# A change to a kernel

A Trainium2 kernel in Tile. Each change is traced through the code before it is run; then its result is given, and at the end why.

## The inputs

From the reference program:

~~~python
D_MODEL = 1024
BATCH = 1
SEQ = 512
DEPTH = 2
CTX_LEN = 256
GRID_W = 64
D_FF = 2816
N_MOD = 9
EPS = 1e-6
ROPE_BASE = 10000.0
Q_BLOCK = 128
MLA_HEADS = 8
MLA_NOPE = 64
MLA_ROPE = 32
MLA_V = 64
MLA_Q_LORA = 384
MLA_KV_LORA = 256
CONV_CH = 512
CONV_WIDTH = 31
HEAD_DIM = 64
GQA_HEADS = 8
GQA_KV_HEADS = 2
NA_HEADS = 8
WIN_H = 8
WIN_W = 16
EVEN_KV_COLS = MLA_KV_LORA + MLA_ROPE
EVEN_CONV_OFF = EVEN_KV_COLS + MLA_Q_LORA
EVEN_COLS = EVEN_CONV_OFF + 2 * CONV_CH
GQA_KV_W = GQA_KV_HEADS * HEAD_DIM
GQA_Q_W = GQA_HEADS * HEAD_DIM
NA_W = NA_HEADS * HEAD_DIM
ODD_KV_COLS = 2 * GQA_KV_W + 2 * NA_W
ODD_COLS = ODD_KV_COLS + GQA_Q_W + NA_W
MIX_OUT = MLA_HEADS * MLA_V + CONV_CH
kernel_name = "hybrid_conv_mla_gqa_natten_dit_block"
_drawn_inputs = setup_inputs
def setup_inputs(seed: int = 0) -> dict:
    key = jax.random.key(seed)
    k_x, k_c, k_ctx, k_cc, k_layers = jax.random.split(key, 5)
    inputs = {
        "x": jax.random.normal(k_x, (BATCH, SEQ, D_MODEL), jnp.float32),
        "c": jax.random.normal(k_c, (BATCH, D_MODEL), jnp.float32),
        "ctx": jax.random.normal(k_ctx, (BATCH, CTX_LEN, D_MODEL), jnp.float32),
        "c_ctx": jax.random.normal(k_cc, (D_MODEL,), jnp.float32),
    }
    layer_keys = jax.random.split(k_layers, DEPTH)
    for i in range(DEPTH):
        inputs.update(_layer_params(layer_keys[i], i))
    return inputs
def setup_inputs(seed=0):
    import zlib
    import numpy as np
    out = dict(_drawn_inputs(seed))
    spreads = {}
    factors = {'ctx': 3.265,
     'l0_mod_b': 3.49,
     'l0_ffn1_norm': 8.0,
     'l0_mix_norm': 8.0,
     'l0_mla_q_norm': 8.0,
     'l0_mla_w_uq': 3.418,
     'l0_mla_kv_norm': 8.0,
     'l0_mla_q_gain': 8.0,
     'l0_mla_k_gain': 8.0,
     'l0_conv_glu_b': 29.136,
     'l0_conv_dw_b': 30.141,
     'l0_conv_ln_g': 41.557,
     'l0_conv_ln_b': 38.529,
     'l0_ffn2_norm': 8.0,
     'l1_mod_b': 4.047,
     'l1_ffn1_norm': 8.0,
     'l1_mix_norm': 8.0,
     'l1_gqa_q_gain': 26.163,
     'l1_gqa_k_gain': 8.0,
     'l1_na_q_gain': 8.0,
     'l1_na_k_gain': 8.0,
     'l1_na_rpb': 57.869,
     'l1_ffn2_norm': 31.92}
    for name, (base, spread) in spreads.items():
        noise = np.random.default_rng([zlib.crc32(name.encode()), seed]).standard_normal(out[name].shape)
        drawn = base * np.exp(spread * noise) if base else spread * noise
        out[name] = __import__('jax').numpy.asarray(drawn.astype(out[name].dtype))
    for name, factor in factors.items():
        out[name] = (out[name] * factor).astype(out[name].dtype)
    return out
~~~

## The kernel

This version passes the check below. Parts that the changes do not touch are left out, as marked.

~~~python
from contextlib import ExitStack
import numpy as np
import concourse.bass as bass
import concourse.tile as tile
from concourse import mybir
F32 = mybir.dt.float32
F32R = mybir.dt.float32r
I32 = mybir.dt.int32
AF = mybir.ActivationFunctionType
ALU = mybir.AluOpType
AX = mybir.AxisListType
D = 1024
DFF = 2816
NF = DFF // 128
NL = 512
NC = 256
NT = NL + NC
EPS = 1e-6
CHUNKS = (8, 7, 7)
AREA = 1544
AREA_A = 1536
AREA_D = 1626
AREA_E = 1566
YW = NL + NC + 45
CW = NL + NC + 15
C1 = NL + 15
MLA_SCALE = 96.0 ** -0.5
HD_SCALE = 64.0 ** -0.5
NEG = -1.0e30
# ... lines 30 to 39 stand in the diff
QN_E = lambda nc: nc.vector
PRE = ()
PRE1 = ()
NKE = lambda nc: nc.vector
OORD = (0, 1, 4, 2, 5, 3, 6, 7)
OSP1 = ((6, 4), (6, 7), (7, 2))
GS = 0
GT = 5
QTV = True
ROPE_E = lambda nc, i: nc.vector
LR, LT, LV = 2, 4, 7
ORD = "SLTXRHMUVB"
HD = 0
FIRST = 98
NLATE = 2
D0 = 4
RBD = 4
RBW = 1
EVQ = ((1, 3), (1, 2, 3, 4, 5), (1, 3))
NS0 = (0, 0, 1, 1)
EVB = (1, 1)
NQA = ()
BA = 1
SPLIT = (1, 1, 2, 4)
QUART = (3, 4, 6, 7)
QUART6 = (2, 4, 5, 6)
_COLS = {}
def _cols():
    if _COLS:
        return _COLS
    off = 0
    for name, n in (
        ("modb0", 72), ("nrm0", 24), ("selv", 2), ("modb1", 72), ("nrm1", 24), ("sel", 8),
        ("kvg", 2), ("qg", 3), ("gq96", 1), ("gk96", 1), ("glub", 8), ("dw", 124), ("dwb", 4),
        ("lng", 4), ("lnb", 4), ("gkr", 32), ("gqr", 32),
        ("gqq", 64), ("gqk", 64),
        ("ident", 128),
    ):
        _COLS[name] = (off, n)
        off += n
    _COLS["_n"] = (off, 0)
    return _COLS
class Kern:
    def __init__(self, tc, es, ins, out, dbg=None):
# ... lines 84 to 101 left out
        self.st = pool("st", 8)
# ... lines 103 to 107 left out
        cols = _cols()
        self.sT = self.cbt()[:, 0:256].rearrange("p (k n) -> p k n", n=32)
        nc.sync.dma_start(self.sT, ins["cT"])
        nc.scalar.activation(self.sT, self.sT, AF.Silu)
        self.small = const.tile([128, cols["_n"][0]], F32, name="small")
        self.small0 = const.tile([128, FIRST], F32, name="small0")
        nc.scalar.dma_start(self.small0, ins["small"][:, :FIRST])
        self.sl = pool("sl", 1)
        self.rb = const.tile([128, NT], F32, name="rb")
        self.acc = const.tile([128, NT], F32, name="acc")
# ... lines 118 to 127 left out
        self.nagq = const.tile([128, 64], F32, name="nagq")
        self.evflip = 0
    def col(self, name):
        o, n = _cols()[name]
        return self.small0[:, o:o + n] if o < FIRST else self.small[:, o:o + n]
# ... lines 133 to 138 left out
    def rows(self, tags, w, n=8, per=2):
        if isinstance(tags, str):
            tags = [tags + str(i) for i in range(4)]
        ts = [self.area(t) for t in tags[:(n + per - 1) // per]]
        return [ts[i // per][:, (i % per) * w:(i % per + 1) * w] for i in range(n)]
    def t768(self):
        return self.tmp.tile([128, CW + 1], F32, name=self.nm("t"), tag="t")[:, :NT]
    def cbt(self):
        return self.cbp.tile([128, 2048], F32, name=self.nm("cb"), tag="cb")
    def mt(self):
        return self.mr.tile([128, 1024], F32, name=self.nm("m"), tag="m")
    def stat(self, n):
        if n <= 8:
            return self.sts.tile([128, 8], F32, name=self.nm("sm"), tag="sm")[:, :n]
        return self.st.tile([128, 48], F32, name=self.nm("st"), tag="st")[:, :n]
# ... lines 154 to 162 left out
    def mm(self, out, l, r, st, sp):
        self.nc.tensor.matmul(out, l.bitcast(F32R), r.bitcast(F32R), start=st, stop=sp)
    def mmf(self, out, l, r, st, sp):
        self.nc.tensor.matmul(out, l, r, start=st, stop=sp)
# ... lines 167 to 174 left out
    def unit(self, src, n, pin=lambda i: i, r=None):
        r = self.raw(src, n) if r is None else r
        hi = self.ws.tile([128, 1024], F32R, name=self.nm("wh"), tag="wh")[:, :n]
        lo = self.ws.tile([128, 1024], F32R, name=self.nm("wl"), tag="wl")[:, :n]
        pin(self.nc.scalar.copy(hi, r))
        pin(self.nc.vector.tensor_tensor(lo, r, hi.bitcast(F32), op=ALU.subtract))
        return hi, lo
# ... lines 182 to 189 left out
    def split(self, hi, lo, src, he="act"):
        hr = hi.bitcast(F32R)
        if he == "act":
            self.nc.scalar.copy(hr, src)
        elif he == "pool":
            self.pcopy(hr, src)
        else:
            self.nc.vector.tensor_copy(hr, src)
        self.tt(lo.bitcast(F32R), src, hi, ALU.subtract)
    def rstd(self, ss, n, inv_n, mul=None, pin=lambda i: i, bits=False):
# ... lines 200 to 206 left out
        for sl, iv in inv_n:
            pin(nc.vector.tensor_scalar(sl(v), sl(ss), iv, EPS, op0=ALU.mult, op1=ALU.add))
        if bits:
            pin(nc.vector.tensor_scalar(s.bitcast(I32), v.bitcast(I32), 1, None, op0=ALU.logical_shift_right))
            pin(nc.vector.tensor_scalar(r.bitcast(I32), s.bitcast(I32), -1.0, float(0x5f3759df), op0=ALU.mult, op1=ALU.add))
# ... lines 212 to 214 left out
        for _ in range(3 if bits else 1):
            pin(nc.vector.scalar_tensor_tensor(t, r, -0.5, v, op0=ALU.mult, op1=ALU.mult))
            pin(nc.vector.tensor_tensor(t, t, r, op=ALU.mult))
            pin(nc.vector.scalar_tensor_tensor(r, t, 1.5, r, op0=ALU.add, op1=ALU.mult))
# ... lines 219 to 221 left out
    def rb_from_acc(self, inv_n, nt, t0=0):
        for f in self.rb_steps(inv_n, nt, lambda i: i, self.t768, t0):
            f()
    def rb_steps(self, inv_n, nt, pin, buf, t0=0):
# ... lines 226 to 234 left out
        def f1():
            r = self.rstd(c["ps"][:, :k], k, inv_n, None, pin, True)
            c["dg"] = buf()[:, :nt]
            pin(nc.vector.tensor_tensor(c["dg"].rearrange("p (t n) -> p t n", n=128), self.col("ident").unsqueeze(1).broadcast_to((128, k, 128)),
# ... lines 239 to 244 left out
        st = [f0, f1]
        for a in range(0, nt, 512):
            b = min(nt, a + 512)
            st += [lambda a=a, b=b: f2(a, b), lambda a=a, b=b: f3(a, b)]
        return st
    def mod_unit(self):
        nc = self.nc
        L, m = self.mq[0]
# ... lines 253 to 265 left out
        self.msb = self.t768()
        nc.vector.tensor_copy(self.msb[:, :256], self.mps[:, 0:256])
    def mod_end(self):
        L = m = 0
        msb = self.msb
        p2 = self.p1()
        for b in range(2):
            self.mmf(p2[:, b * 8:b * 8 + 8], msb[:, b * 128:(b + 1) * 128], self.col("sel"), True, True)
        o = self.mod[L][:, m * 8:(m + 1) * 8, :].rearrange("p (c b) v -> p b c v", c=4)
        mb = self.col(f"modb{L}")[:, m * 8:(m + 1) * 8].rearrange("p (c b) -> p b c", c=4)
        self.tt(o, p2[:, :16].rearrange("p (b c v) -> p b c v", b=2, c=4),
                mb.unsqueeze(3).broadcast_to((128, 2, 4, 2)), ALU.add)
    def mod_col(self, f, u):
        nc = self.nc
        pin = self.pin
# ... lines 281 to 284 left out
        m = self.t768()[:, 0:128]
        self.mcol = {**getattr(self, "mcol", {}), f: m}
        pin(nc.vector.tensor_copy(m, p[:, 0:128]))
    def mod_sel(self, f):
        nc = self.nc
        pin = self.pin
        m = self.mcol.pop(f)
        q = self.p1()[:, 0:2]
        pin(nc.tensor.matmul(q, m, self.col("selv"), start=True, stop=True))
        pin(nc.vector.tensor_scalar(self.am[:, f, :], q, self.b1[:, f:f + 1], self.col("nrm0")[:, f:f + 1], op0=ALU.add, op1=ALU.mult))
    def mod_dve(self):
        nc = self.nc
        if self.cb is None:
            self.cb = self.cbt()
            nc.sync.dma_start(self.cb, self.I["cB"])
            nc.scalar.activation(self.cb, self.cb, AF.Silu)
        L, m = self.mq[0]
        nv = self.mv(L, m)
        f = m * 8 + self.mk
        u = self.mt()
        nc.sync.dma_start(u, self.I[f"modt{L}"][f - 16 * (L == 0)])
        for v in range(nv):
            o = u
            if v < nv - 1:
                o = self.tmp.tile([128, CW + 1], F32, name=self.nm("t"), tag="t")[:, :512].bitcast(mybir.dt.bfloat16)
# ... lines 310 to 312 left out
        if self.mk == 8:
# ... lines 314 to 316 left out
            self.tt(o, o, self.col(f"modb{L}")[:, m * 8:(m + 1) * 8].unsqueeze(2).broadcast_to((128, 8, nv)), ALU.add)
# ... lines 318 to 323 left out
        while (L, m) in self.mq:
            self.mod_dve()
    def set_am(self, L, j, m):
        g = self.col(f"nrm{L}")[:, j * 8:(j + 1) * 8].unsqueeze(2).broadcast_to((128, 8, 2))
        nv = self.mv(L, m)
        self.stt(self.am[:, :, :nv], self.mod[L][:, m * 8:(m + 1) * 8, :nv], 1.0, g[:, :, :nv], ALU.add, ALU.mult)
    def segs(self, lat_only):
        return ((0, NL, 0),) if lat_only else ((0, NL, 0), (NL, NT, 1))
    def sq_acc(self, d, b, a=0, pin=lambda i: i):
# ... lines 333 to 336 left out
        else:
            t = self.t768()[:, :b - a]
            pin(self.nc.scalar.activation(t, x, AF.Square))
            self.tt(acc, acc, t, ALU.add, self.nc.gpsimd)
    def prep(self, d, lat_only, pin=None):
        for a, b, v in self.segs(lat_only):
            s = self.am[:, d, v:v + 1]
            if pin:
                hi, x = self.xh[d][:, a:b], self.xv[d][:, a:b]
                pin(self.nc.scalar.activation(hi.bitcast(F32R), x, AF.Copy, scale=s))
                pin(self.nc.vector.scalar_tensor_tensor(self.xl[d][:, a:b].bitcast(F32R), x, s, hi, op0=ALU.mult, op1=ALU.subtract))
                continue
            self.pcopy(self.xh[d][:, a:b].bitcast(F32R), self.xv[d][:, a:b], s)
            self.stt(self.xl[d][:, a:b].bitcast(F32R), self.xv[d][:, a:b], s, self.xh[d][:, a:b], ALU.mult, ALU.subtract)
    def prep_rows(self, lat_only):
        W = 514 if lat_only else 770
        self.xh = self.rows("B", W)
        self.xl = self.rows("C", W)
    def prep_shift(self, L, m, lat_only):
        W = 514 if lat_only else 770
        sh = self.mod[L][:, m * 8:(m + 1) * 8, :]
        for d in range(8):
            sd = sh[:, d, 0:1].broadcast_to((128, 2)) if lat_only else sh[:, d, :]
            self.split(self.xh[d][:, W - 2:W], self.xl[d][:, W - 2:W], sd, "dve")
    def shift_cols(self, L, m):
        xs = self.xs4.rearrange("p (k s v) -> p k s v", k=8, s=2)
        self.split(xs[:, :, 0, :], xs[:, :, 1, :], self.mod[L][:, m * 8:(m + 1) * 8, :], "dve")
    def ffn(self, win, wout, lat_only, after, mid=None, late=None, fill=(), raws=(), split=None):
        nc = self.nc
        nt = NL if lat_only else NT
# ... lines 367 to 375 left out
        rb = self.rb_steps(1.0 / D, nt, lambda i: i, self.t768)
        rb = rb[:1] + [None] * RBW + rb[1:]
        off = 0
        d0 = 8 if split is None else D0
# ... lines 380 to 389 left out
        def product(u):
# ... lines 391 to 395 left out
            if u < n_late:
                kept.append((u, w))
# ... lines 398 to 407 left out
        def head():
# ... lines 409 to 412 left out
            for u in range(2):
                kept.append((u, ws[u]))
# ... lines 415 to 432 left out
        def gate_mul(j, pin=lambda i: i):
            r = []
            for u in (2 * j, 2 * j + 1):
                r.append(self.t768())
                pin(nc.vector.tensor_tensor(r2(r[-1]), v2(pt[u]), r2(self.rb), op=ALU.mult))
            return r
        def gate(j, h, l, su=None):
            pg, pu = pt[2 * j], pt[2 * j + 1]
            w2 = self.stat(4)
            for p, o in ((pg, 0), (pu, 2)):
                if 2 * j + o // 2 < n_late:
                    nc.vector.tensor_reduce(w2[:, o:o + 2], p[:, 768:772].rearrange("p (s v) -> p v s", s=2), axis=AX.X, op=ALU.add)
# ... lines 445 to 447 left out
            for a, b, v in self.segs(lat_only):
                nc.scalar.activation(sg[:, a:b], sg[:, a:b], AF.Silu, bias=w2[:, v:v + 1])
                self.stt(up[:, a:b], up[:, a:b], w2[:, 2 + v:3 + v], sg[:, a:b], ALU.add, ALU.mult)
            self.split(h, l, up[:, :nt])
        def back(d, hh, hl, n, og):
# ... lines 453 to 460 left out
            for a, b, o in og:
                v = int(a == NL)
                self.stt(self.xv[d][:, a:b], p[:, o:o + b - a], self.hg[:, d, v:v + 1], self.xv[d][:, a:b], ALU.mult, ALU.add)
        n_late = NLATE if late else 0
        u = j = 0
        if late:
            head()
            rb = [f for f in self.rb_steps(1.0 / D, nt, self.pin, self.t768)]
            tiny = lambda u, a, b: lambda: [shift_mm(u, k) for k in range(a, b)]
            hooks = {0: fill[4:6], 1: fill[6:] + rb[:1], 2: [self.mod_end, late[2], rb[1], late[3]], 4: [tiny(0, 0, 4)], 5: [tiny(0, 4, 8)] + rb[2:4],
                     6: [tiny(1, 0, 4)] + rb[4:], 7: [tiny(1, 4, 8), lambda: su.append(gate_mul(0, self.pin))]}
# ... lines 472 to 484 left out
        for ci, n in enumerate(CHUNKS):
            hh = self.rows(self.HA, nt, n)
            hl = self.rows("E", nt, n)
# ... lines 488 to 496 left out
            for d in range(8):
                if not (last and d > 5):
                    self.bg()
                if last and d >= d0:
                    back(d, hh, hl, n, og[:1])
                    split(d, 0)
# ... lines 503 to 506 left out
            if last and d0 < 8:
                for d in range(d0, 8):
                    back(d, hh, hl, n, og[1:])
                    split(d, 1)
# ... lines 511 to 514 left out
    def mix_rows(self):
        self.hh = self.rows("B", NT)
        self.hl = self.rows("C", NT)
    def mix_h(self, L, m, segs):
        for d in range(8):
            t = self.t768()
            hh, hl = self.hh[d], self.hl[d]
            for a, b, v in segs:
                self.stt(t[:, a:b], self.xv[d][:, a:b], self.am[:, d, v:v + 1], self.rb[:, a:b], ALU.mult, ALU.mult)
            for a, b, v in segs:
                sh = self.mod[L][:, m * 8 + d, v:v + 1]
                self.nc.scalar.activation(hh[:, a:b].bitcast(F32R), t[:, a:b], AF.Identity, bias=sh)
                self.stt(hl[:, a:b].bitcast(F32R), t[:, a:b], sh, hh[:, a:b], ALU.add, ALU.subtract)
    def sweep(self, src, off, N, kper, tiles, first=None, mid=None):
# ... lines 529 to 540 left out
        for k in range(0, 8, kper):
            kn = min(kper, 8 - k)
            kept.append((k, kn, self.unit(src[:, off + k * N:off + (k + kn) * N], kn * N)))
# ... lines 544 to 550 left out
    def up_tile(self, ps, hi, lo, t, ws, c0, N):
        n = len(ws)
        ts = slice(t * 128, (t + 1) * 128)
        for k in range(n):
            wh, wl = ws[k]
            for j, (h, w) in enumerate(((hi, wh), (lo, wh), (hi, wl))):
                self.mm(ps[:, :N], h[k][:, ts], w[:, c0:c0 + N], k == 0 and j == 0, k == n - 1 and j == 2)
    def pin(self, ins):
        self.tc.keep_in_program_order(ins)
    def flow(self, items, wo, pre):
        nc = self.nc
        pin = self.pin
        st = {}
        later = []
        bias = {}
        put = []
        N = len(items)
        for i in range(N + LV):
            for o in ORD:
                if o == "B" and i + BA < N or o == "S" and i == 0:
                    for b in range(0 if o == "S" else i + BA, i + BA + (o == "B")):
                        if b not in bias:
                            bias[b] = items[b][4]() if len(items[b]) > 4 else None
# ... lines 574 to 576 left out
                elif o == "T" and LT <= i < N + LT:
                    P, _, m = st[i - LT]
                    pt = self.pdb()
                    for k in range(m // 128):
                        ks = slice(k * 128, (k + 1) * 128)
                        pin(nc.tensor.transpose(pt[:, ks], P[:, ks], self.col("ident")))
                    PT = self.t768()
                    pin(nc.scalar.copy(PT[:, :m], pt[:, :m]))
                    st[i - LT] = PT
                elif o == "R" and LR <= i < N + LR:
                    P, sm, m = st[i - LR]
# ... lines 588 to 590 left out
                elif o == "M" and i < N:
                    if bias[i] is not None:
                        pin(nc.vector.tensor_tensor(ps[:, 0:256], ps[:, 0:256], bias.pop(i), op=ALU.add))
                    nm = self.stat(1)
                    pin(nc.vector.tensor_reduce(nm, ps[:, :n], axis=AX.X, op=ALU.max, negate=True))
                    P = self.t768()
                    sm = self.stat(1)
                    pin(nc.scalar.activation(P[:, :n], ps[:, :n], AF.Exp, bias=nm, accum_out=sm))
                    st[i] = (P, sm, n)
                elif o == "V" and i >= LV:
                    put.append(items[i - LV][2](st.pop(i - LV)))
# ... lines 602 to 610 left out
                elif o == "U" and i in pre:
                    self.pre.append(self.unit(wo[len(self.pre)], 1024, pin))
# ... lines 613 to 617 left out
    def pair_values(self, PT, second, col, v0, v1):
        self.PTs.append(PT)
# ... lines 620 to 624 left out
        for kt in range(n):
            for i, v in enumerate((v0[kt], v1[kt])):
                self.pin(self.nc.tensor.matmul(self.po[i * 64:(i + 1) * 64, col:col + 128], v,
# ... lines 628 to 642 left out
    def rope_tables(self, gname, cname, n, h):
        T = self.t768()[:, :4 * n * h].rearrange("p (i t j) -> p i t j", i=4, t=n)
        g = self.col(gname)
        tb = self.t768()[:, :2 * n * h]
# ... lines 647 to 653 left out
    def conv_unit(self, c):
        nc = self.nc
        pp = []
        for gu in range(2):
            wh, wl = self.unit(self.I["wconv"][c * 2 + gu], 1024)
            p = self.pd()
            pp.append(p)
            for k in range(8):
                ks = slice(k * 128, (k + 1) * 128)
                for i, (w, x) in enumerate(((wh, self.hh), (wh, self.hl), (wl, self.hh))):
                    for a, b in ((0, 512), (512, 768)):
                        self.mm(p[:, a:b], w[:, ks], x[k][:, a:b], k == 0 and i == 0, k == 7 and i == 2)
        sg = self.t768()
        gb = self.col("glub")
        nc.scalar.activation(sg, pp[1][:, :768], AF.Sigmoid, bias=gb[:, 4 + c:5 + c])
        yl = self.yb[c][:, 15:527].rearrange("p (r w) -> p w r", r=8)
        self.stt(yl, pp[0][:, 0:512].rearrange("p (w r) -> p w r", r=8), gb[:, c:c + 1],
                 sg[:, 0:512].rearrange("p (w r) -> p w r", r=8), ALU.add, ALU.mult)
        self.stt(self.yb[c][:, 15 + C1:15 + C1 + NC], pp[0][:, 512:768], gb[:, c:c + 1], sg[:, 512:768], ALU.add, ALU.mult)
    def conv_fan(self, c, Y):
        nc = self.nc
        y = self.yb[c]
        n = CW + 28
        for s in range(4):
            for g in range(4):
                m = min(n, YW - s)
                e = (nc.sync, nc.scalar)[(s + g) % 2]
                e.dma_start(Y[g][32 * s:32 * s + 32, 0:m], y[32 * g:32 * g + 32, s:s + m])
    def conv_mm(self, c, Y):
        nc = self.nc
        wd = self.mt()
        nc.sync.dma_start(wd, self.I["wdw"][PEC.index(c)])
        p = self.pd()
        for j in range(8):
            for a, b, o in LNREG:
# ... lines 689 to 694 stand in the diff
        nc = self.nc
        y = self.yb[c]
        cv = self.cv[c]
        dw = self.col("dw")[:, c * 31:(c + 1) * 31]
        for w in range(lo, hi):
            yw = y[:, w:w + CW]
            if w == 0:
                pin(nc.scalar.activation(cv, yw, AF.Identity, bias=self.col("dwb")[:, c:c + 1], scale=dw[:, 0:1]))
            else:
                pin(nc.vector.scalar_tensor_tensor(cv, yw, dw[:, w:w + 1], cv, op0=ALU.mult, op1=ALU.add))
    def conv_ln(self):
        nc = self.nc
        pin = self.pin
        cv = self.cv
        def centre(c):
            for a, b, o in LNREG:
                y = cv[c][:, o:o + b - a]
                pin(nc.vector.tensor_tensor(y, y, self.rb[:, a:b], op=ALU.add))
        def sq(c):
            t = self.acc if c == 0 else self.mt()
            for a, b, o in LNREG:
                pin(nc.scalar.activation(t[:, a:b], cv[c][:, o:o + b - a], AF.Square))
            if c:
                pin(nc.gpsimd.tensor_tensor(self.acc, self.acc, t[:, :NT], op=ALU.add))
        def scale(c):
            for a, b, o in LNREG:
                y = cv[c][:, o:o + b - a]
                pin(nc.vector.tensor_tensor(y, y, self.rb[:, a:b], op=ALU.mult))
        rb = self.rb_steps(1.0 / 512, NT, pin, self.mt)
        mm = lambda i: (rb[i](), rb[i + 1])[1]
        st = [lambda c=c: (lambda: centre(c)) for c in range(4)]
        st += [lambda c=c: sq(c) for c in range(4)]
        st += [lambda: mm(0), lambda: mm(2), lambda: mm(4)]
        st += [lambda c=c: scale(c) for c in range(4)]
# ... lines 729 to 752 stand in the diff
        self.cv = self.rows(["D2", "D3"], CW, 4)
        E0, E1, E2 = (self.area(n) for n in ("E0", "E1", "E2"))
        natB = [E0[:, 384 * t:384 * (t + 1)] for t in range(4)] + [E1[:, 384 * t:384 * (t + 1)] for t in range(2)]
        natA = [E1[:, 768 + 256 * t:1024 + 256 * t] for t in range(3)] + [E2[:, 256 * t:256 * (t + 1)] for t in range(3)]
        kr = E2[:, 768:960].rearrange("p (t n) -> p t n", t=6)
        Y = [self.area(n)[:, :CW + 28] for n in ("A0", "A1", "A2", "A3")]
        for a in Y:
            nc.gpsimd.memset(a[96:128, CW + 27:CW + 28], 0.0)
        for c in range(4):
            for a, b in ((0, 15), (527, 542), (YW - 15, YW)):
                nc.vector.memset(self.yb[c][:, a:b], 0.0)
        self.tt(self.gcomb[:, :], self.col("gq96"), self.col("gk96"), ALU.mult)
        pt = self.sweep(self.I["wA"], 0, 288, 3, range(6), 4)
        sA = self.stat(12)
        for t in range(6):
            nc.vector.tensor_copy(natA[t], pt[t][:, 0:256])
            nc.vector.tensor_copy(kr[:, t, :], pt[t][:, 256:288])
            junk = self.t768()
            nc.scalar.activation(junk[:, :256], pt[t][:, 0:256], AF.Square, accum_out=sA[:, 2 * t:2 * t + 1])
            nc.scalar.activation(junk[:, 256:288], pt[t][:, 256:288], AF.Square, accum_out=sA[:, 2 * t + 1:2 * t + 2])
        v2 = lambda a, i: a.rearrange("p (t i) -> p t i", i=2)[:, :, i]
        rA = self.rstd(sA, 12, [(lambda a: v2(a, 0), 1.0 / 256), (lambda a: v2(a, 1), 1.0 / 32)])
        for t in range(6):
            self.pcopy(natA[t], natA[t], rA[:, 2 * t:2 * t + 1])
        self.conv_unit(0)
        self.conv_unit(1)
        self.conv_fan(1, Y)
        self.conv_unit(2)
        self.conv_unit(3)
        self.conv_mm(1, Y)
# ... lines 783 to 785 left out
        for t in range(6):
            (nc.scalar.copy if EVB[0] else nc.vector.tensor_copy)(natB[t], pt[t])
            junk = self.t768()
            nc.scalar.activation(junk[:, :384], pt[t], AF.Square, accum_out=sB[:, t:t + 1])
        rB = self.rstd(sB, 6, 1.0 / 384)
        for t in range(6):
            nc.scalar.activation(natB[t], natB[t], AF.Copy, scale=rB[:, t:t + 1])
# ... lines 793 to 797 left out
        for k, (hi, lo) in enumerate(((X[:, 0:1024], X[:, 1024:2048]), (E3[:, 0:1024], self.mt()))):
            r = self.raw(self.I["wukv"][k], 1024)
            self.split(hi, lo, r)
            wk.append((hi, lo))
        cq6 = self.rows("B", NT, 6)
        ck4 = self.rows(["B3", "C3"], NT, 4)
        ckh, ckl = ck4[:2], ck4[2:]
        cqh, cql = cq6[:3], cq6[3:]
        def lora_t(nat, hi, lo, n, gn):
            for k in range(n):
                p = self.pd()
                for t in range(6):
                    nc.tensor.transpose(p[:, t * 128:(t + 1) * 128], nat[t][:, k * 128:(k + 1) * 128], self.col("ident"))
                g = self.col(gn)[:, k:k + 1]
                nc.scalar.activation(hi[k].bitcast(F32R), p[:, :768], AF.Copy, scale=g)
                self.stt(lo[k].bitcast(F32R), p[:, :768], g, hi[k], ALU.mult, ALU.subtract)
# ... lines 814 to 817 left out
        K = [hv(a[:, i * 768:(i + 1) * 768]) for a in Ka for i in range(2)]
        h8 = lambda a: a.rearrange("p (h e) -> p h e", h=8)
        self.tt(kr, kr, v2(rA, 1).unsqueeze(2).broadcast_to((128, 6, 32)), ALU.mult)
        gk = self.col("gkr")
        self.tt(kr[:, 4:6, :], kr[:, 4:6, :], gk.unsqueeze(1).broadcast_to((128, 2, 32)), ALU.mult)
        T = self.rope_tables("gkr", "ropem", 4, 16)
        tm = [self.t768()[:, 0:64].rearrange("p (t j) -> p t j", t=4) for _ in range(4)]
# ... lines 825 to 827 left out
        self.tt(x1, tm[0], tm[1], ALU.subtract)
        self.tt(x2, tm[2], tm[3], ALU.add)
        for t in range(6):
            self.evac(K[t][:, :, 64:96], kr[:, t, :].unsqueeze(1).broadcast_to((128, 8, 32)))
        Qa = [self.area(n)[:, 0:1536] for n in ("E0", "E1", "C2")]
        Q = [hv(a[:, i * 768:(i + 1) * 768]) for a in Qa for i in range(2)]
        ws = [self.unit(self.I["wuq"][k], 768) for k in range(3)]
        T = self.rope_tables("gqr", "ropem", 4, 16)
        gq = self.col("gqr")
        for u in range(3):
# ... lines 838 to 840 left out
            for i in range(2):
# ... lines 842 to 847 left out
                sq = self.t768()
                nc.scalar.activation(sq, p[:, 0:768], AF.Square)
                nc.vector.tensor_reduce(sQ[:, i * 8:i * 8 + 8], h8(sq[:, 0:512]), axis=AX.X, op=ALU.add)
                nc.vector.tensor_reduce(sQ[:, 16 + i * 8:24 + i * 8], h8(sq[:, 512:768]), axis=AX.X, op=ALU.add)
# ... lines 852 to 858 left out
            tm = [self.t768()[:, 0:512].rearrange("p (t h s j) -> p t h s j", t=2, h=8, s=2) for _ in range(2)]
# ... lines 860 to 863 left out
            self.tt(qr[:, :, :, 0:16], tm[0][:, :, :, 0, :], tm[0][:, :, :, 1, :], ALU.subtract)
            self.tt(qr[:, :, :, 16:32], tm[1][:, :, :, 0, :], tm[1][:, :, :, 1, :], ALU.add)
            self.tt(qn, qn, rv(rQ[:, 0:16], 64), ALU.mult, nc.gpsimd if QNP[u] else None)
        V = self.rows("C", 512, 6, 3)
        Kp = [a.rearrange("p (t h e) -> p t h e", t=2, e=96) for a in Ka]
        for t in range(6):
# ... lines 870 to 875 left out
            sq = self.t768()
# ... lines 877 to 879 left out
            nc.vector.tensor_reduce(sK[:, i * 8:i * 8 + 8], h8(sq[:, 0:512]), axis=AX.X, op=ALU.add)
            if i:
                rK = self.rstd(sK, 16, 1.0 / 64)
                kn = Kp[t // 2][:, :, :, 0:64]
                self.tt(kn, kn, rK.rearrange("p (t h) -> p t h", t=2).unsqueeze(3).broadcast_to((128, 2, 8, 64)), ALU.mult, QN_E(nc))
        for c in (0, 2):
            self.conv_taps(c, 0, 31)
        bufs = [self.rows(t, NT, 4) for t in (["B0", "B1"], ["B3", "C3"], ["E2", "E3"])]
        def quarter(h, j, pin=self.pin):
            kth, ktl, qth, qtl = (b[0:96, :] for b in bufs[h % 3])
            p = (self.p1() if pin == self.pin else self.pd())[0:96, 0:384]
            nat, hi, lo = (K, kth, ktl) if j < 2 else (Q, qth, qtl)
            t0 = (j % 2) * 3
            cs = slice(t0 * 128, t0 * 128 + 384)
            hi, lo = hi[:, cs], lo[:, cs]
            for t in range(3):
                pin(nc.tensor.transpose(p[:, t * 128:(t + 1) * 128], nat[t0 + t][:, h, :], self.col("ident")))
            g = self.gcomb[0:96, :] if j < 2 else self.ones[0:96, 0:1]
            if HI_ACT:
                pin(nc.scalar.activation(hi.bitcast(F32R), p, AF.Copy, scale=g))
            else:
                pin(nc.vector.tensor_scalar(hi.bitcast(F32R), p, g, None, op0=ALU.mult))
            f = lambda: pin(nc.vector.scalar_tensor_tensor(lo.bitcast(F32R), p, g, hi, op0=ALU.mult, op1=ALU.subtract))
            if pin == self.pin and LO_LATER:
                return f
            f()
        mu = self.pd()
        for a, b, o in LNREG:
            for c in range(4):
                nc.tensor.matmul(mu[:, a:b], self.ones, self.cv[c][:, o:o + b - a], start=c == 0, stop=c == 3)
        nc.scalar.activation(self.rb, mu[:, 0:NT], AF.Copy, scale=-1.0 / 512)
# ... lines 911 to 916 stand in the diff
            if j > 1:
                if 0 not in orow:
                    orow[0] = self.rows(["E2", "E3"], NT, 4)
                hi, lo = orow[0][j - 2], orow[0][j]
            else:
                hi, lo = self.rows([("D0", "D1")[j]], NT, 2)
            pin(nc.scalar.copy(hi.bitcast(F32R), O[j]))
            pin(nc.vector.tensor_tensor(lo.bitcast(F32R), O[j], hi, op=ALU.subtract))
            return hi, lo
        orow = {}
        def mk(h, t):
            gs, n = (((0, 512, 0), (512, 768, 512)), 768) if t < 4 else (((512, 768, 0),), 256)
            kt0, nk = (0, 6) if t < 4 else (4, 2)
            def S():
                kth, ktl, qth, qtl = (b[0:96, :] for b in bufs[h % 3])
                ts = slice(t * 128, (t + 1) * 128)
                s = self.pda()
                for j, (q, k) in enumerate(((qth, kth), (qtl, kth), (qth, ktl))):
                    for a, b, o in gs:
                        self.pin(nc.tensor.matmul(s[:, o:o + b - a], q[:, ts].bitcast(F32R), k[:, a:b].bitcast(F32R),
                                                  start=j == 0, stop=j == 2))
                return s
            def V_(PT):
                vs = [V[kt0 + kt][:, h * 64:(h + 1) * 64] for kt in range(nk)]
                self.pair_values(PT, t % 2, (t // 2) * 128, vs, vs)
                if t == 5:
                    return self.put_heads(O[h // 2], h, 0, 384, True)
            ex = []
            if Q3 and h == 0 and t == 0:
                ex.append(lambda: quarter(0, 3))
            if 1 <= t <= 4 and h < 7:
# ... lines 948 to 959 stand in the diff
        e = (self.nc.vector, self.nc.gpsimd, self.nc.vector, self.nc.gpsimd)
        for i, y in enumerate((x1, x2, x1, x2)):
            self.tt(tm[i], y, T[i].unsqueeze(1).broadcast_to((128, nh, 32)), ALU.mult, e[i])
        self.tt(x1, tm[0], tm[1], ALU.subtract)
        self.tt(x2, tm[2], tm[3], ALU.add, self.nc.gpsimd)
    def head_stats(self, src, dst, sq, nh):
        self.nc.scalar.activation(sq[:, :nh * 64], src, AF.Square)
        self.nc.vector.tensor_reduce(dst, sq[:, :nh * 64].rearrange("p (h e) -> p h e", h=nh), axis=AX.X, op=ALU.add)
    def odd_mixer(self):
        nc = self.nc
        A0, A1, D2, D3, E2, E3 = (self.area(n) for n in ("A0", "A1", "D2", "D3", "E2", "E3"))
        h8 = lambda a: a.rearrange("p (h e) -> p h e", h=8)
        cq = [h8(A0[:, 512 * t:512 * (t + 1)]) for t in range(3)] + [h8(A1[:, 0:512])]
        ck = A1[:, 512:1280].rearrange("p (t h e) -> p t h e", t=6, h=2)
        nkr = [self.area(n)[:, 0:1536] for n in ("A2", "A3")]
        nk = [h8(a[:, 512 * t:512 * (t + 1)]) for a in nkr for t in range(3)]
        nqr = [D2[:, 0:1536], D3[:, 0:512]]
        nv = self.rows(["D0", "D1"], 512, 6, 3)
        nq = [h8(D2[:, 512 * t:512 * (t + 1)]) for t in range(3)] + [h8(D3[:, 0:512])]
        cv = D3[:, 512:1280].rearrange("p (t n) -> p t n", t=6)
        bias = self.rows(["E0", "E1"], 384, 8, 4)
        v64 = E2[:, 0:1536].rearrange("p (t n) -> p t n", t=3)
        X = self.cbt()
        self.cb = None
        tms = [X[:, i * 256:(i + 1) * 256] for i in range(3)]
        cnt = []
        mask = E3[:, 0:1024].rearrange("p (b y) -> p b y", b=4)
        nc.scalar.dma_start(mask, self.I["mask"].rearrange("p (b y) -> p b y", b=4))
        for h in range(8):
            nc.scalar.dma_start(bias[h], self.I["rpbT"][:, h * 384:(h + 1) * 384])
        W = self.I["wodd"]
# ... lines 991 to 993 left out
        for t in range(4):
            (nc.scalar.copy if t in EVQ[0] else nc.vector.tensor_copy)(cq[t], hv(pt[t], 8))
            self.head_stats(pt[t], sq_[:, t * 8:(t + 1) * 8], self.t768(), 8)
        pt = self.sweep(W, 4096, 256, 4, range(6))
        sk_ = self.stat(12)
        for t in range(6):
            nc.vector.tensor_copy(ck[:, t], hv(pt[t][:, 0:128], 2))
            nc.scalar.copy(cv[:, t], pt[t][:, 128:256])
            self.head_stats(pt[t][:, 0:128], sk_[:, t * 2:(t + 1) * 2], self.t768(), 2)
# ... lines 1003 to 1008 left out
        self.tt(ck[:, 4:6], ck[:, 4:6], self.col("gqk").unsqueeze(1).unsqueeze(1).broadcast_to((128, 2, 2, 64)), ALU.mult)
# ... lines 1010 to 1013 left out
        tb = self.t768()[:, :128]
        nc.sync.dma_start(tb, self.I["nag"])
        self.tt(self.nagq, tb[:, 0:64], tb[:, 64:128], ALU.mult)
        pt = self.sweep(W, 6144, 512, 2, range(6))
        snk = self.stat(48)
        for t in range(6):
            (nc.scalar.copy if t in EVQ[1] else nc.vector.tensor_copy)(nk[t], hv(pt[t], 8))
            self.head_stats(pt[t], snk[:, t * 8:(t + 1) * 8], self.t768(), 8)
        rnk = self.rstd(snk, 48, 1.0 / 64)
        for t in range(6):
            self.tt(nk[t], nk[t], rnk[:, t * 8:(t + 1) * 8].unsqueeze(2).broadcast_to((128, 8, 64)), ALU.mult, NKE(nc))
            self.tt(nk[t], nk[t], self.nagq.unsqueeze(1).broadcast_to((128, 8, 64)), ALU.mult, NKE(nc))
        pt = self.sweep(W, 14336, 512, 2, range(4))
        snq = self.stat(32)
        for t in range(4):
            (nc.scalar.copy if t in EVQ[2] else nc.vector.tensor_copy)(nq[t], hv(pt[t], 8))
            self.head_stats(pt[t], snq[:, t * 8:(t + 1) * 8], self.t768(), 8)
# ... lines 1031 to 1035 left out
        for g in range(2):
            kd.append([self.t768() for _ in range(2)])
# ... lines 1038 to 1040 left out
            self.tt(kdv[1].bitcast(F32R), src, kdv[0], ALU.subtract)
        gk = {}
        def gq_split(h, pin):
# ... lines 1044 to 1053 left out
            def f():
                for ts, x in xs:
                    pin(nc.vector.tensor_tensor(pv[:, ts, 1, :], x, pv[:, ts, 0, :].bitcast(F32), op=ALU.subtract))
# ... lines 1057 to 1065 left out
        def gqa_T():
            kk4 = self.rows(["B0", "B1"], NT, 4)
# ... lines 1068 to 1086 left out
        B2, C1, C2 = (self.area(n) for n in ("B2", "C1", "C2"))
        Og = [B2[:, 512 * j:512 * (j + 1)] for j in range(3)] + [C2[:, 0:512]]
        On = [C1[:, 512 * j:512 * (j + 1)] for j in range(3)] + [C2[:, 512:1024]]
# ... lines 1090 to 1095 left out
        def na_split(h, j):
# ... lines 1097 to 1100 left out
            if j < 2:
                kv = kp[:, j * 384:(j + 1) * 384].rearrange("p (t s e) -> p t s e", t=3, s=2)
                x = nkr[j][:, :, hs]
                hi, lo = kv[:, :, 0, :], kv[:, :, 1, :]
            else:
# ... lines 1106 to 1109 left out
                hi, lo = qv[:, 0, ts], qv[:, 1, ts]
                x = x.unsqueeze(2).broadcast_to((128, x.shape[1], 2, 64))
            self.pin(nc.gpsimd.tensor_scalar(hi.bitcast(F32R), x, 1.0, 1.0, op0=ALU.mult, op1=ALU.mult))
            return lambda: self.pin(nc.vector.tensor_tensor(lo.bitcast(F32R), x, hi, op=ALU.subtract))
# ... lines 1114 to 1122 left out
        def mkg(h, t):
# ... lines 1124 to 1131 left out
            def V_(PT):
                vs = [cv[:, kt, g * 64:(g + 1) * 64] for kt in range(6)]
                self.pair_values(PT, t % 2, (t // 2) * 128, vs, vs)
# ... lines 1135 to 1138 left out
        def mkn(h, b):
# ... lines 1140 to 1152 left out
            def B():
                tm = tms[len(cnt) % 3]
                cnt.append(0)
                self.pin(nc.gpsimd.tensor_tensor(tm, bias[h][:, y0:y0 + 256], mask[:, b, :], op=ALU.add))
# ... lines 1157 to 1164 left out
        def osplit(j, pin=plain):
            if j not in done:
                n = OORD.index(j)
                a_ = "A0 A1 A2 A3 E0 E1".split()[n // 3 * 2:n // 3 * 2 + 2]
                if n % 3 == 0:
                    orow[n // 3] = self.rows(a_, 512, 6, 3)
                hi, lo = orow[n // 3][n % 3], orow[n // 3][3 + n % 3]
                o = Og[j] if j < 4 else On[j - 4]
                pin(nc.scalar.copy(hi.bitcast(F32R), o))
                f = lambda: pin(nc.vector.tensor_tensor(lo.bitcast(F32R), o, hi, op=ALU.subtract))
                done[j] = (hi, lo)
# ... lines 1176 to 1179 left out
        def add(it, ex):
            items.append((it[0], it[1], it[2], ex) + tuple(it[3:]))
        L = lambda f, *a: (lambda: f(*a))
        for t in range(4):
            add(mkg(0, t), [L(na_split, 0, j) for j in range(4) if NS0[j] == t] + [L(na_quarter, 0, j) for j in range(4) if j + 1 == t])
        for h in range(8):
# ... lines 1186 to 1189 left out
            for i, q in enumerate(seq):
# ... lines 1191 to 1193 left out
                ex = []
                if h == 0 and i == 0:
                    ex.append(L(na_quarter, 0, 3))
                if h < 7:
                    ex += [L(na_split, h + 1, j) for j in range(4) if SPLIT[j] == i]
                    ex += [L(na_quarter, h + 1, j) for j in range(4) if (QUART if h < 6 else QUART6)[j] == i]
                if h < 6:
                    if i == GS:
                        ex.append(L(gq_split, h + 2, P_))
                    if i == GT:
                        ex.append(L(gq_T, h + 2, P_))
                if (h, i) in OSP1:
                    ex.append(L(osplit, OORD[OSP1.index((h, i))], P_))
                add(it[int(q[1])], ex)
# ... lines 1208 to 1212 left out
    def mix_out(self, wo, ops, L, lat_only, after):
        nc = self.nc
        nt = NL if lat_only else NT
        for d in range(8):
            nc.scalar.dma_start(self.xv[d][:, :nt], self.I["xs"][:, d, :nt])
        for d in range(8):
            wh, wl = self.pre.pop(0) if self.pre else self.unit(wo[d], 1024)
            p = self.pd()
            for n, k in enumerate(KORD):
                ks = slice(k * 128, (k + 1) * 128)
                oh, ol = ops[k]
                for i, (w, h) in enumerate(((wh, oh), (wh, ol), (wl, oh))):
                    for a, b, v in self.segs(lat_only):
                        self.mm(p[:, a:b], w[:, ks], h[:, a:b], n == 0 and i == 0, n == 7 and i == 2)
            for a, b, v in self.segs(lat_only):
                self.stt(self.xv[d][:, a:b], p[:, a:b], self.mod[L][:, 40 + d, v:v + 1], self.xv[d][:, a:b], ALU.mult, ALU.add)
# ... lines 1229 to 1233 left out
    def build(self):
# ... lines 1235 to 1239 left out
        self.xv = self.rows("A", NT)
        raws, cols = [], []
        for d in range(8):
            cols.append(self.area(f"D{d - 2}")[:, 0:1024] if 2 <= d < 6 else self.mt())
            nc.sync.dma_start(cols[d], I["modp"][d])
            nc.sync.dma_start(self.xv[d], I["xT"][:, d, :])
            if d == 0:
                raws += [self.raw(I["win0a"][u], 1024) for u in range(2)]
        nc.scalar.dma_start(self.small[:, FIRST:], I["small"][:, FIRST:])
        self.b1 = self.stat(8)
        nc.vector.tensor_scalar(self.b1, self.col("modb0")[:, 8:16], 1.0, None, op0=ALU.add)
        nc.vector.tensor_copy(self.identr, self.col("ident"))
        self.prep_rows(False)
        def first0(step, d):
            if d > 7:
                return
            if step == 0:
                self.mod_col(d, cols[d])
            else:
                self.mod_sel(d)
                self.prep(d, False, self.pin)
        for L in range(2):
            last = L == 1
            nt = NL if last else NT
            def gate(m):
                self.need(L, m)
                self.set_hg(L, m, 0.5)
            def spill(d, segs=self.segs(False)):
                for a, b, v in segs:
                    self.sq_acc(d, b, a)
                    if not (last and v):
                        nc.gpsimd.dma_start(I["xs"][:, d, a:b], self.xv[d][:, a:b])
            segs = self.segs(False)
            def halves(d, v):
                spill(d, segs[v:v + 1])
# ... lines 1275 to 1282 stand in the diff
                self.need(L, 4)
                self.need(L, 3)
                self.set_am(L, 1, 4)
            first = dict(late=(first0, lambda d: self.sq_acc(d, NT, 0, self.pin), lambda: self.shift_cols(0, 0), lambda: self.prep_shift(0, 0, False)), raws=raws, fill=[self.mod_unit] * 8) if L == 0 else {}
            self.ffn(I[f"win{L}a"], I[f"wout{L}a"], False, spill, {0: lambda: gate(2), 2: ready}, split=halves, **first)
            self.dump(f"f1_{L}")
            ops = self.odd_mixer() if last else self.even_mixer()
            self.xv = self.rows("D" if last else "A", nt)
            self.need(L, 7)
            self.set_am(L, 2, 7)
            self.need(L, 6)
            self.prep_rows(last)
            self.prep_shift(L, 6, last)
            def after_mix(d):
                self.prep(d, last)
                self.sq_acc(d, nt)
            self.mix_out(I[f"wo{L}"], ops, L, last, after_mix)
            self.dump(f"mx_{L}")
            def mid2():
                if not last:
                    self.need(1, 1)
                    self.set_am(1, 0, 1)
                    self.need(1, 0)
                    self.prep_rows(False)
                    self.prep_shift(1, 0, False)
            def after2(d):
                if last:
                    nc.scalar.dma_start(self.out[:, d, :], self.xv[d])
                else:
                    self.prep(d, False)
                    self.sq_acc(d, NT)
# ... lines 1314 to 1322 left out
def _wout(w):
    w = w.reshape(NF, 128, 8, 128)
    o, f0 = [], 0
    for n in CHUNKS:
        for d in range(8):
            o.append(w[f0:f0 + n, :, d].transpose(1, 0, 2).reshape(-1))
# ... lines 1329 to 1336 left out
def _rope(dim):
    t = np.arange(NL)
# ... lines 1339 to 1341 left out
    col = (t % 64).astype(np.float32)
    ang = np.concatenate([row[:, None] * inv, col[:, None] * inv], axis=-1).astype(np.float32)
    lay = lambda a: np.ascontiguousarray(_perm(a).reshape(4, 128, -1).transpose(1, 0, 2).reshape(128, -1).astype(np.float32))
    return lay(np.cos(ang)), lay(np.sin(ang))
def _perm(a):
    return a.reshape(8, 64, -1).transpose(1, 0, 2).reshape(NL, -1)
# ... lines 1348 to 1356 left out
def _mask():
    m = np.full((128, 4, 32, 8), NEG, np.float32)
    st = (0, 8, 24, 32)
    for b in range(4):
        for c in range(16):
            col = 16 * b + c
            s = min(max(col - 8, 0), 48) - st[b]
            m[c * 8:(c + 1) * 8, b, s:s + 16, :] = 0.0
    return m.reshape(128, -1)
def layout(a):
# ... lines 1367 to 1369 left out
    r["xT"] = np.ascontiguousarray(tok.T.reshape(8, 128, NT).transpose(1, 0, 2))
# ... lines 1371 to 1378 left out
    cols = _cols()
    small = np.zeros((128, cols["_n"][0]), np.float32)
    def put(name, v):
        o, n = cols[name]
        small[:v.shape[0] if v.ndim == 2 else 128, o:o + n] = v
    rep = lambda v: np.broadcast_to(v, (128, v.shape[0]))
    for L in range(2):
# ... lines 1386 to 1416 left out
    put("lng", _pp(a["l0_conv_ln_g"]))
    put("lnb", _pp(a["l0_conv_ln_b"]))
# ... lines 1419 to 1426 left out
    r["small"] = small
# ... lines 1428 to 1447 left out
def build(nc, arrays, dbg=()):
# ... lines 1449 to 1451 left out
    out = nc.dram_tensor("out_0", (128, 8, NL), F32, kind="ExternalOutput").ap()
    ins["xs"] = nc.dram_tensor("xs", (128, 8, NT), F32).ap()
    dg = {n: nc.dram_tensor("dbg_" + n, (128, 8, NT), F32, kind="ExternalOutput").ap() for n in dbg}
# ... lines 1455 to 1457 left out
def kernel(**inputs):
# ... lines 1459 to 1465 left out
    o = o.transpose(2, 1, 0).reshape(64, 8, D).transpose(1, 0, 2).reshape(1, NL, D)
    return np.ascontiguousarray(o)
~~~

## The check

Each version is built for the chip and then run in the instruction-level simulator with its race detector on. The run must end, and the outputs must be finite and agree with the reference within bounds. A version can fail by a data race, a semaphore race, a deadlock, NaN or inf, wrong values, a read of memory that it has not written, or a refusal by the build. The simulator fills memory that was never written with NaN and refuses most reads of bytes that still belong to an earlier tile. Tile gives a tile its slot at its first write; tiles of one tag take their slots in the order in which the code first writes them, while other ready work may be reordered; a deadlock over slots is found when the kernel is built. The race detector takes semaphore waits and drains, with what follows from them, as order. Queue order serves between TensorE's matmuls and transposes, except in the row-tile case below; on another engine it does not order a compute instruction's write after an earlier compute instruction's read, whatever the distance. It also counts as data races, when nothing orders them, two engines on one PSUM bank and 32-partition quadrant, reads included; two matmuls from different row tiles of one tiling mode into one bank and quadrant; and two Pool instructions in which different Q7 cores both read or both write the same 16 partitions, the cores being counted from each operand's start partition. A wait on an engine's compute instruction covers its earlier compute instructions. Most reads of SBUF or PSUM bytes last written under another tensor's name are refused, padding included.

## Change 1, to the kernel above

~~~diff
--- before.py
+++ after.py
@@ -30,10 +30,10 @@
 LNREG = ((0, 512, 0), (512, 768, C1))
 PEC = (1, 3)
 LNS = (5, 6, 7, 8, 9, 11, 13, 15, 23, 29, 30, 31, 32, 33, 34)
+CAS = (35, 36, 41, 42, 43, 44, 47)
 HI_ACT = True
 LO_LATER = True
-CONVHI = "pool"
-KORD = (0, 1, 2, 5, 3, 4, 7, 6)
+KORD = (0, 1, 4, 5, 2, 6, 7, 3)
 OSP = (24, 36, 46)
 QNP = (0, 0, 0)
 Q3 = 0
@@ -689,6 +689,7 @@
                 for g in range(4):
                     nc.tensor.matmul(p[32 * g:32 * g + 32, a:b], wd[:, j * 128 + 32 * g:j * 128 + 32 * g + 32],
                                      Y[g][:, o + 4 * j:o + 4 * j + b - a], start=j == 0, stop=j == 7, tile_position=(0, 32 * g))
+        nc.gpsimd.memset(self.cv[c][:, NL:C1], 0.0)
         for a, b, o in LNREG:
             nc.scalar.activation(self.cv[c][:, o:o + b - a], p[:, a:b], AF.Identity, bias=self.col("dwb")[:, c:c + 1])
     def conv_taps(self, c, lo, hi, pin=lambda i: i):
@@ -729,24 +730,32 @@
         return st
     def conv_act(self):
         nc = self.nc
-        ops = []
-        for c0, th, tl in ((0, "E0", "E1"), (2, "D2", "D3")):
-            ss = []
-            for c in (c0, c0 + 1):
-                z = self.cv[c]
-                s = self.t768()
-                g = self.col("lng")[:, c:c + 1]
-                bb = self.col("lnb")[:, c:c + 1]
-                nc.scalar.activation(s[:, 0:512].rearrange("p (w r) -> p r w", r=8),
-                                     z[:, 0:512].rearrange("p (r w) -> p r w", r=8), AF.Silu, bias=bb, scale=g)
-                nc.scalar.activation(s[:, 512:768], z[:, C1:C1 + 256], AF.Silu, bias=bb, scale=g)
-                ss.append(s)
-            hi = self.rows([th], NT, 2)
-            lo = self.rows([tl], NT, 2)
-            for i in range(2):
-                self.split(hi[i], lo[i], ss[i], CONVHI)
-                ops.append((hi[i], lo[i]))
-        return ops
+        pin = self.pin
+        hf = self.nagq[:, 0:8]
+        o = _cols()["lng"][0]
+        nc.vector.tensor_scalar(hf, self.small[:, o:o + 8], 0.5, None, op0=ALU.mult)
+        th, hi, lo = {}, {}, {}
+        def half(c):
+            th[c] = self.mt()[:, :CW]
+            g, b = hf[:, c:c + 1], hf[:, 4 + c:5 + c]
+            pin(nc.scalar.activation(th[c], self.cv[c], AF.Tanh, bias=b, scale=g))
+            pin(nc.scalar.activation(self.cv[c], self.cv[c], AF.Identity, bias=b, scale=g))
+            return lambda: pin(nc.vector.scalar_tensor_tensor(th[c], th[c], 1.0, self.cv[c], op0=ALU.add, op1=ALU.mult))
+        def parts(c):
+            if c % 2 == 0:
+                a, b = (("E0", "E1"), ("D2", "D3"))[c // 2]
+                hi[c], hi[c + 1] = self.rows([a], NT, 2)
+                lo[c], lo[c + 1] = self.rows([b], NT, 2)
+            vs = ((lambda x: x[:, 0:512].rearrange("p (w r) -> p w r", r=8), th[c][:, 0:512].rearrange("p (r w) -> p w r", r=8)),
+                  (lambda x: x[:, 512:768], th[c][:, C1:C1 + 256]))
+            for f, x in vs:
+                pin(nc.gpsimd.tensor_scalar(f(hi[c]).bitcast(F32R), x, 1.0, 1.0, op0=ALU.mult, op1=ALU.mult))
+            def low():
+                for f, x in vs:
+                    pin(nc.vector.tensor_tensor(f(lo[c]).bitcast(F32R), x, f(hi[c]), op=ALU.subtract))
+            return low
+        st = [lambda c=c, f=f: f(c) for f, c in ((half, 0), (half, 1), (parts, 0), (parts, 1), (half, 2), (half, 3), (parts, 2), (parts, 3))]
+        return st, hi, lo
     def even_mixer(self):
         nc = self.nc
         self.yb = self.rows(["D0", "D1"], YW, 4)
@@ -911,6 +920,7 @@
         for j in (2, 3, 0, 1):
             quarter(0, j, lambda i: i)
         ln = self.conv_ln()
+        act, ch, cl = self.conv_act()
         O = self.rows(["B2", "A3"], NT, 4)
         done = {}
         def osplit(j, pin=lambda i: i):
@@ -948,12 +958,16 @@
                 ex.append(lambda: quarter(h + 1, t - 1))
             if h * 6 + t in OSP:
                 ex.append(lambda: done.update({OSP.index(h * 6 + t): osplit(OSP.index(h * 6 + t), self.pin)}))
+            if h * 6 + t in CAS:
+                ex.append(act[CAS.index(h * 6 + t)])
             if h * 6 + t in LNS:
                 ex.append(ln[LNS.index(h * 6 + t)])
             return S, n, V_, ex
         self.flow([mk(h, t) for h in range(8) for t in range(6)], self.I["wo0"], PRE)
         ops = [osplit(j) if j not in done else done[j] for j in range(4)]
-        return ops + self.conv_act()
+        for f in act[len(CAS):]:
+            f()()
+        return ops + [(ch[c], cl[c]) for c in range(4)]
     def rope_q(self, x, T, nh):
         tm = [self.t768()[:, 0:nh * 32].rearrange("p (h j) -> p h j", h=nh) for _ in range(4)]
         x1, x2 = x[:, :, 0:32], x[:, :, 32:64]
@@ -1275,8 +1289,8 @@
                 if v and d == RBD:
                     self.rb_from_acc(1.0 / D, NL)
                     self.mix_rows()
+                    self.mix_h(L, 3, segs[:1])
                 if v and d == 7:
-                    self.mix_h(L, 3, segs[:1])
                     self.rb_from_acc(1.0 / D, NT, NL)
                     self.mix_h(L, 3, segs[1:])
             def ready():
~~~

### Trace

1. The diff, hunk by hunk.
- Constants: `CAS` is added, `CONVHI` goes, and `KORD` is reordered.
- `conv_mm`: a Pool memset of `cv[c][:, NL:C1]` is added, columns 512:527, for c = 1, 3.
- `conv_act`: it now returns deferred steps `half` and `parts`. It touches `nagq[:, 0:8]`, `small`, tag "m", `cv` (D2, D3), and new tiles on E0, E1, D2, D3. Tanh replaces Silu.
- `even_mixer`: `conv_act()` is called after `conv_ln()`. `act[0..6]` run at items 35, 36, 41, 42, 43, 44, 47, and `act[7]` runs after `flow`.
- `halves`: `mix_h(L, 3, segs[:1])` moves from d == 7 to d == RBD = 4 of the v = 1 pass.

2. `KORD = (0, 1, 4, 5, 2, 6, 7, 3)` is a permutation of 0..7. The start and stop flags follow `n`, not `k`, so only the summation order changes.

3. The arithmetic. Let z = g·x + b and h = z/2. Then silu(z) = z·sigmoid(z) = h·(1 + tanh h).
- `hf` is 0.5 times columns `lng` (4) and `lnb` (4), which are adjacent in `_cols`. So `hf[:, c]` is g/2 and `hf[:, 4 + c]` is b/2.
- Tanh writes tanh h into `th`, Identity writes h into `cv`, and the DVE step forms `(th + 1.0) * cv`.
- `lng` lies beyond FIRST = 98, so `self.small` is the right tile. It is loaded by `dma_start(self.small[:, FIRST:], ...)`.
- `nagq` is written before it is read. `odd_mixer` overwrites all 64 columns later, on the same tile.
The values agree with the old form.

4. Who writes the 783 columns that `half` reads? CW = 512 + 256 + 15 = 783 and C1 = 527. For c = 0 and 2, tap 0 of `conv_taps` writes all of `cv`. For c = 1 and 3, LNREG writes 0:512 and 527:783, and the new memset fills 512:527. The memset starts at partition 0 on Pool, and its destination is SBUF. The gap is read by ScalarE and DVE, but `parts` never takes it. `th` at width 783 fits the 1024 columns of `mt`.

5. The views in `parts`. The old code wrote `s[w*8 + r] = z[r*64 + w]`. The new output view `"p (w r) -> p w r"` and input view `"p (r w) -> p w r"` are both [128, 64, 8] and give the same map. Context columns 527:783 go to 512:768. The Pool `tensor_scalar` into F32R has the form used in `na_split`, with SBUF operands that both start at partition 0. Core k therefore keeps its own 16 partitions in every one of these instructions.

6. Order against `conv_ln`. LNS has 15 entries for 15 steps, and the scale steps for c = 0..3 fall on items 31, 32, 33, 34. `half(0)` comes at item 35 and `half(1)` at 36, both after their scaling. The scale steps and the Tanh and Identity of `half` are traced at the same hook, so program order holds.

7. In-place hazard in `half`. Tanh reads `cv[c]` and Identity then writes it on the same queue. The detector does not accept queue order here. Both accesses are on one tile, which Tile tracks for write-after-read, and Tile is stated to emit all semaphores. `pin` adds ordering and removes none. `th[c]` and `cv[c]` both start at partition 0 for the two-input DVE step.

8. Deferred closures. `flow` runs returned functions through `later`; those lines (602 to 610) are left out. The existing `centre` steps and `quarter` return closures in the same way. The tightest pairs follow.
- `half(2)` is at 43 and `parts(2)` at 47, four items apart.
- `half(3)` is at 44, and its DVE step must be traced before the `low` of item 47.
- The `low` of item 47 must be run before `flow` ends, and the loop has LV = 7 further trips.
`quarter(h + 1, 3)` at t = 4 has its closure needed by `S` two items later, so a delay of three items suffices. `act[7]` is run at once by `f()()`.

9. Slot reuse on E0 and E1 at item 41. The earlier tenants are `Qa`, on E0, E1, C2. Their last readers are the Q quarters for head 7: `quarter(7, 2)` at item 39 and `quarter(7, 3)` at item 40. The transposes read Q inside that call, and the deferred part reads only PSUM, `g` and `hi`. The first new write comes at item 41, after both, so the pinned order has no cycle. `parts(1)` at 42 uses the rows that `parts(0)` created.

10. Slot reuse on D2 and D3 at item 47. `cv[0], cv[1]` sit in D2 and `cv[2], cv[3]` in D3. D2 is last read by the closure of `half(1)`, near item 37. D3 is last read by the closure of `half(3)`, near item 45. The new hi goes to D2 and the new lo to D3, both sourced from `th` and not from `cv`. The releases precede the writes.

11. Tag "m". The `bufs` of pool `mr` is left out. `th[0]` lives from 35 to the `low` of 41, `th[1]` from 36 to the `low` of 42, `th[2]` from 43, and `th[3]` from 44 to after `flow`.
- With `low` deferred by one item, `th[0]` is free by the time `th[2]` is written, and `th[1]` by the time `th[3]` is, so two slots could serve.
- In `build`, `cols` takes four `mt` tiles.
- The `sq` and `rb_steps` uses of `mt` end by item 30.
No cycle follows from the printed lines.

12. The moved `mix_h`. At d == 4 of the context pass, `rb_from_acc(1.0 / D, NL)` writes `rb[:, 0:512]` and `mix_rows` creates the B and C tiles.
- With d0 = 4, the latent halves of all d were finished in the first loop, before the second loop `for d in range(d0, 8)`. So `xv[d][:, 0:512]` is final. The existing `rb_from_acc` at this point depends on the same fact.
- `am` and `mod` come from `ready`, the hook at chunk 2. Its call site is left out, but `gate(2)` and `ready` are keyed by chunk and the spill happens in that chunk's back phase.
- The first writes to B and C now come before `back` for d = 5..7, which reads `hh` from `self.HA` and `hl` from "E". The value of `HA` is left out. The kernel uses D0 to D3 for `cols` and D0 and D1 for `yb`, and B and C hold `xh` and `xl`, whose last reads are the front products of chunk 2. The printed lines show no reader of B or C in `back`.
- The later `back` calls write `xv[d][:, 512:768]`, disjoint from the columns read here.

13. Removed waits. The old `split` and Silu steps go together with their tiles. `mix_out` still waits on each hi and lo through its reads.

14. No fault is shown by the printed lines. The riskiest new access is the full-width read of `cv[1]` and `cv[3]`, closed by `memset(self.cv[c][:, NL:C1], 0.0)`. Next come the slot handovers on E0, D3 and "m", which close by item order, with a deadlock at build as the residual risk. The forecast is a pass.

Verdict before the run: it passes the check (chance of passing: 70 in 100).

### Result

The version passed the check.

## Why change 1 passed

A near version read memory that it had not written, or went out of bounds:

~~~text
RuntimeError: Attempt to read data for sbuf tensor D2_632_4994 (id: 554) accessed memory that's potentially conflicting with
  - D2_407_3404 (line 138, 
~~~

From that version to this one:

~~~diff
--- before.py
+++ after.py
@@ -690,4 +690,5 @@
                     nc.tensor.matmul(p[32 * g:32 * g + 32, a:b], wd[:, j * 128 + 32 * g:j * 128 + 32 * g + 32],
                                      Y[g][:, o + 4 * j:o + 4 * j + b - a], start=j == 0, stop=j == 7, tile_position=(0, 32 * g))
+        nc.gpsimd.memset(self.cv[c][:, NL:C1], 0.0)
         for a, b, o in LNREG:
             nc.scalar.activation(self.cv[c][:, o:o + b - a], p[:, a:b], AF.Identity, bias=self.col("dwb")[:, c:c + 1])
~~~

The exposed place is `half`, which reads `self.cv[c]` over all CW = 783 columns. For c = 0, 2, tap 0 of `conv_taps` writes the full row. For c = 1, 3, `conv_mm` writes only the LNREG ranges 0:512 and 527:783, so 15 columns stay unwritten. The earlier kernel was protected because `conv_act` read `z[:, 0:512]` and `z[:, C1:C1 + 256]`, and `conv_ln` kept to LNREG.

The line `nc.gpsimd.memset(self.cv[c][:, NL:C1], 0.0)` writes the gap under the current tile's name, and it is all the near version lacks. `self.rows(["D2", "D3"], CW, 4)` puts `cv[1]` in the second half of D2, so the gap is columns 1295:1310 of that tile. The message refuses a read of `D2_632_4994` that conflicts with `D2_407_3404`, an earlier D2 tile. It names no instruction; the reader is likely the Tanh of `half(1)`. `cv[3]` in D3 has the same gap, which the run likely did not reach.

The deciding rule is the check's, shown by the message: most reads of bytes last written under another tensor's name are refused, padding included. `parts` never takes the gap columns, so the code gives them no path to the output. A chip run is not run, and the simulator pass settles nothing there.

The trace in hindsight. Step 4 decided it: it counted 783 columns read, found 512:527 unwritten by LNREG, and closed on the memset.

Step 8 is false in "needed by `S` two items later". `quarter(h + 1, 3)` fills Q columns 384:768, which `S` first reads at t = 3 of the next head, five items later.

Steps 8, 11 and 12 rested on left-out lines: the `later` handling, the `bufs` of `mr` and the body of `rb_steps`, `self.HA` and the place of the `ready` call. The pass settles those doubts for the simulator: no slot deadlock on E0, E1, D2, D3 or "m", no reported race in the in-place Identity, and correct values from the moved `mix_h`.

To carry over. When a change widens a read from separate ranges to a whole row of a reused slot, list the columns each producer path writes under the current tile's name, and check that gap columns have a writer even if their values are discarded.
